# Loading of the per-head vectors moved from the setup task into the first block's preparation, in a hybrid gMLP/SSD kernel whose tasks are interleaved with Strassen matmul steps

A Trainium2 kernel in Tile, reviewed for correctness before it was run.

## The reference

~~~python
import jax, jax.numpy as jnp
from jax import lax
import numpy as np
D_MODEL = 1024
BATCH = 1
SEQ = 2048
DEPTH = 1
MIX_WIDTH = 2 * D_MODEL
CHUNK = 128
GMLP_WIDTH = MIX_WIDTH // 2
GMLP_HEADS = 8
GMLP_HEAD_DIM = GMLP_WIDTH // GMLP_HEADS
SSD_WIDTH = MIX_WIDTH - GMLP_WIDTH
SSD_HEAD_DIM = 64
SSD_HEADS = SSD_WIDTH // SSD_HEAD_DIM
SSD_GROUPS = 4
HEADS_PER_GROUP = SSD_HEADS // SSD_GROUPS
D_STATE = 128
CONV_WIDTH = 4
CONV_DIM = SSD_WIDTH + 2 * SSD_GROUPS * D_STATE
IN_COLS = 3 * GMLP_WIDTH + SSD_WIDTH + CONV_DIM + SSD_HEADS
SPLITS = (GMLP_WIDTH, 2 * GMLP_WIDTH, 3 * GMLP_WIDTH,
          3 * GMLP_WIDTH + SSD_WIDTH, 3 * GMLP_WIDTH + SSD_WIDTH + CONV_DIM)
EPS = 1e-6
DT_MIN = 1e-3
DT_MAX = 1e-1
kernel_name = "hymba_gmlp_ssd_hybrid"
def rms_norm(x, w):
    xf = x.astype(jnp.float32)
    y = xf * lax.rsqrt(jnp.mean(xf * xf, axis=-1, keepdims=True) + EPS)
    return (y * w.astype(jnp.float32)).astype(x.dtype)
def grouped_rms_norm(x, w, group_size):
    shp = x.shape
    xf = x.astype(jnp.float32).reshape(*shp[:-1], shp[-1] // group_size, group_size)
    y = xf * lax.rsqrt(jnp.mean(xf * xf, axis=-1, keepdims=True) + EPS)
    return (y.reshape(shp) * w.astype(jnp.float32)).astype(x.dtype)
def layer_norm(x, w, b):
    xf = x.astype(jnp.float32)
    mu = jnp.mean(xf, axis=-1, keepdims=True)
    xc = xf - mu
    y = xc * lax.rsqrt(jnp.mean(xc * xc, axis=-1, keepdims=True) + EPS)
    return (y * w.astype(jnp.float32) + b.astype(jnp.float32)).astype(x.dtype)
def causal_depthwise_conv(x, w, b):
    k, c = w.shape
    out = lax.conv_general_dilated(
        x, w[:, None, :].astype(x.dtype), window_strides=(1,), padding=[(k - 1, 0)],
        dimension_numbers=('NWC', 'WIO', 'NWC'), feature_group_count=c)
    return out + b.astype(x.dtype)
def spatial_gating(u, v, zg, v_norm_w, v_norm_b, ws, bs, out_norm_w):
    bsz, seq, _ = u.shape
    nc = seq // CHUNK
    vn = layer_norm(v, v_norm_w, v_norm_b).reshape(bsz, nc, CHUNK, GMLP_HEADS, GMLP_HEAD_DIM)
    causal = jnp.tril(jnp.ones((CHUNK, CHUNK), dtype=bool))
    ws_c = jnp.where(causal[None], ws, 0.0)
    s = jnp.einsum('hts,bcshd->bcthd', ws_c.astype(vn.dtype), vn) + bs.T[None, None, :, :, None]
    s = s.reshape(bsz, seq, GMLP_WIDTH)
    y = u * s * jax.nn.silu(zg)
    return grouped_rms_norm(y, out_norm_w, GMLP_HEAD_DIM)
def ssd_mixer(xbc, z, dt_raw, conv_w, conv_b, dt_bias, a_log, d_skip, norm_w):
    bsz, seq, _ = xbc.shape
    nc = seq // CHUNK
    f32 = jnp.float32
    xbc = jax.nn.silu(causal_depthwise_conv(xbc, conv_w, conv_b))
    xs, bm, cm = jnp.split(xbc, [SSD_WIDTH, SSD_WIDTH + SSD_GROUPS * D_STATE], axis=-1)
    xs = xs.astype(f32).reshape(bsz, nc, CHUNK, SSD_GROUPS, HEADS_PER_GROUP, SSD_HEAD_DIM)
    bm = bm.astype(f32).reshape(bsz, nc, CHUNK, SSD_GROUPS, D_STATE)
    cm = cm.astype(f32).reshape(bsz, nc, CHUNK, SSD_GROUPS, D_STATE)
    dt = jax.nn.softplus(dt_raw.astype(f32) + dt_bias.astype(f32))
    dt = dt.reshape(bsz, nc, CHUNK, SSD_GROUPS, HEADS_PER_GROUP)
    a = -jnp.exp(a_log.astype(f32)).reshape(SSD_GROUPS, HEADS_PER_GROUP)
    da_cs = jnp.cumsum(dt * a, axis=2)
    xdt = xs * dt[..., None]
    causal = jnp.tril(jnp.ones((CHUNK, CHUNK), dtype=bool))[None, None, :, :, None, None]
    seg = da_cs[:, :, :, None] - da_cs[:, :, None, :]
    decay = jnp.exp(jnp.where(causal, seg, -jnp.inf))
    cb = jnp.einsum('bclgn,bcsgn->bclsg', cm, bm)
    y_diag = jnp.einsum('bclsg,bclsgr,bcsgrp->bclgrp', cb, decay, xdt)
    decay_to_end = jnp.exp(da_cs[:, :, -1:] - da_cs)
    states = jnp.einsum('bclgn,bclgr,bclgrp->bcgrpn', bm, decay_to_end, xdt)
    chunk_decay = jnp.exp(da_cs[:, :, -1])
    def step(carry, inp):
        st, dec = inp
        return carry * dec[..., None, None] + st, carry
    init = jnp.zeros_like(states[:, 0])
    _, prev_states = lax.scan(step, init, (jnp.moveaxis(states, 1, 0), jnp.moveaxis(chunk_decay, 1, 0)))
    prev_states = jnp.moveaxis(prev_states, 0, 1)
    y_off = jnp.einsum('bclgn,bcgrpn,bclgr->bclgrp', cm, prev_states, jnp.exp(da_cs))
    d = d_skip.astype(f32).reshape(SSD_GROUPS, HEADS_PER_GROUP)[:, :, None]
    y = (y_diag + y_off + xs * d).reshape(bsz, seq, SSD_WIDTH).astype(z.dtype)
    return grouped_rms_norm(y * jax.nn.silu(z), norm_w, SSD_WIDTH // SSD_GROUPS)
def hybrid_layer(x, pre_w, w_in, v_norm_w, v_norm_b, ws, bs, gmlp_norm_w,
                 conv_w, conv_b, dt_bias, a_log, d_skip, ssd_norm_w, w_out, post_w):
    h = rms_norm(x, pre_w)
    proj = jnp.einsum('bld,dc->blc', h, w_in)
    u, v, zg, z, xbc, dt_raw = jnp.split(proj, SPLITS, axis=-1)
    y_a = spatial_gating(u, v, zg, v_norm_w, v_norm_b, ws, bs, gmlp_norm_w)
    y_b = ssd_mixer(xbc, z, dt_raw, conv_w, conv_b, dt_bias, a_log, d_skip, ssd_norm_w)
    mixed = jnp.einsum('blc,cd->bld', jnp.concatenate([y_a, y_b], axis=-1), w_out)
    return x + rms_norm(mixed, post_w)
def setup_inputs(seed: int = 0) -> dict:
    key = jax.random.key(seed)
    ks = jax.random.split(key, 18)
    nrm = jax.random.normal
    dt = jnp.exp(jax.random.uniform(ks[10], (DEPTH, SSD_HEADS)) * (np.log(DT_MAX) - np.log(DT_MIN)) + np.log(DT_MIN))
    return {
        "x": nrm(ks[0], (BATCH, SEQ, D_MODEL), jnp.float32),
        "pre_norm_w": 1.0 + 0.02 * nrm(ks[1], (DEPTH, D_MODEL)),
        "w_in": nrm(ks[2], (DEPTH, D_MODEL, IN_COLS)) * D_MODEL ** -0.5,
        "gmlp_v_norm_w": 1.0 + 0.02 * nrm(ks[3], (DEPTH, GMLP_WIDTH)),
        "gmlp_v_norm_b": 0.02 * nrm(ks[4], (DEPTH, GMLP_WIDTH)),
        "gmlp_ws": nrm(ks[5], (DEPTH, GMLP_HEADS, CHUNK, CHUNK)) * CHUNK ** -0.5,
        "gmlp_bs": 1.0 + 0.02 * nrm(ks[6], (DEPTH, GMLP_HEADS, CHUNK)),
        "gmlp_norm_w": 1.0 + 0.02 * nrm(ks[7], (DEPTH, GMLP_WIDTH)),
        "conv_w": nrm(ks[8], (DEPTH, CONV_WIDTH, CONV_DIM)) * CONV_WIDTH ** -0.5,
        "conv_b": 0.02 * nrm(ks[9], (DEPTH, CONV_DIM)),
        "dt_bias": dt + jnp.log(-jnp.expm1(-dt)),
        "a_log": jnp.log(jax.random.uniform(ks[11], (DEPTH, SSD_HEADS), minval=1.0, maxval=16.0)),
        "d_skip": 1.0 + 0.02 * nrm(ks[12], (DEPTH, SSD_HEADS)),
        "ssd_norm_w": 1.0 + 0.02 * nrm(ks[13], (DEPTH, SSD_WIDTH)),
        "w_out": nrm(ks[14], (DEPTH, MIX_WIDTH, D_MODEL)) * MIX_WIDTH ** -0.5,
        "post_norm_w": 1.0 + 0.02 * nrm(ks[15], (DEPTH, D_MODEL)),
    }
def reference(x, pre_norm_w, w_in, gmlp_v_norm_w, gmlp_v_norm_b, gmlp_ws, gmlp_bs, gmlp_norm_w,
              conv_w, conv_b, dt_bias, a_log, d_skip, ssd_norm_w, w_out, post_norm_w):
    h = x
    for i in range(DEPTH):
        h = hybrid_layer(h, pre_norm_w[i], w_in[i], gmlp_v_norm_w[i], gmlp_v_norm_b[i],
                         gmlp_ws[i], gmlp_bs[i], gmlp_norm_w[i], conv_w[i], conv_b[i],
                         dt_bias[i], a_log[i], d_skip[i], ssd_norm_w[i], w_out[i], post_norm_w[i])
    return h
_first_inputs = setup_inputs
def setup_inputs(seed=0):
    import zlib
    import numpy as np
    out = dict(_first_inputs(seed))
    spreads = {}
    factors = {'gmlp_v_norm_w': 8.0,
     'gmlp_v_norm_b': 8.0,
     'gmlp_bs': 8.0,
     'gmlp_norm_w': 5.762,
     'conv_b': 3.814,
     'd_skip': 8.0,
     'ssd_norm_w': 5.512,
     'post_norm_w': 4.049}
    for name, (base, spread) in spreads.items():
        noise = np.random.default_rng([zlib.crc32(name.encode()), seed]).standard_normal(out[name].shape)
        drawn = base * np.exp(spread * noise) if base else spread * noise
        out[name] = __import__('jax').numpy.asarray(drawn.astype(out[name].dtype))
    for name, factor in factors.items():
        out[name] = (out[name] * factor).astype(out[name].dtype)
    return out
_narrow_inputs = setup_inputs
def setup_inputs(seed=0):
    out = dict(_narrow_inputs(seed))
    wider = {'gmlp_v_norm_w': 8.88,
     'gmlp_v_norm_b': 8.59,
     'gmlp_bs': 9.19,
     'gmlp_norm_w': 4.62,
     'd_skip': 6.31,
     'ssd_norm_w': 4.68,
     'post_norm_w': 3.32}
    for name, times in wider.items():
        mean = out[name].mean()
        out[name] = (mean + times * (out[name] - mean)).astype(out[name].dtype)
    return out
_drawn_inputs = setup_inputs
def setup_inputs(seed=0):
    import zlib
    import numpy as np
    out = dict(_drawn_inputs(seed))
    spreads = {}
    factors = {}
    for name, (base, spread) in spreads.items():
        noise = np.random.default_rng([zlib.crc32(name.encode()), seed]).standard_normal(out[name].shape)
        drawn = base * np.exp(spread * noise) if base else spread * noise
        out[name] = __import__('jax').numpy.asarray(drawn.astype(out[name].dtype))
    for name, factor in factors.items():
        out[name] = (out[name] * factor).astype(out[name].dtype)
    return out
~~~

## The kernel before

This version read memory that it had not written, or went out of bounds:

~~~text
RuntimeError: Attempt to read data for sbuf tensor hvec_204 (id: 16) accessed memory that's uninitialized
~~~

~~~python
from contextlib import ExitStack, nullcontext
import concourse.bass as bass
import concourse.tile as tile
from concourse import mybir
from concourse.masks import make_identity, make_upper_triangular
from concourse._compat import with_exitstack
F32 = mybir.dt.float32
F32R = mybir.dt.float32r
AF = mybir.ActivationFunctionType
ALU = mybir.AluOpType
PSUM = bass.MemoryType.PSUM
DRAM = bass.MemoryType.DRAM
P = 128
T = 512
NB = 4
NT = T // P
DM = 1024
KT = DM // P
NH = 16
NG = 4
HG = NH // NG
HD = 64
GC = HG * HD
WC = 512
EPS = 1e-6
RUN = 1.36
SPACE = 2.5
LOOK_A = 2
LOOK_B = 3
PAIRS = ((2, 0), (3, 1))
PRODS = {
    "M4": ([(1, 1, 1)], [(1, 1, 0), (-1, 0, 0)]),
    "M2": ([(1, 1, 0), (1, 1, 1)], [(1, 0, 0)]),
    "M5": ([(1, 0, 0), (1, 0, 1)], [(1, 1, 1)]),
    "M3": ([(1, 0, 0)], [(1, 0, 1), (-1, 1, 1)]),
    "M1": ([(1, 0, 0), (1, 1, 1)], [(1, 0, 0), (1, 1, 1)]),
    "M7": ([(1, 0, 1), (-1, 1, 1)], [(1, 1, 0), (1, 1, 1)]),
    "M6": ([(1, 1, 0), (-1, 0, 0)], [(1, 0, 0), (1, 0, 1)]),
}
SETS = (("M4", "M2"), ("M5", "M3"), ("M1", "M7"), ("M6",))
@with_exitstack
def hybrid_kernel(ctx: ExitStack, tc: tile.TileContext, x, x_t, pre_w, w_u, w_dt,
                  v_w, v_b, ws_t, bs_t, gn_w, conv_w, conv_b, dt_bias, a_log, d_skip, sn_w,
                  post_w, out):
    nc = tc.nc
    const = ctx.enter_context(tc.tile_pool(name="const", bufs=1))
    apool = ctx.enter_context(tc.tile_pool(name="apool", bufs=3))
    bpool = ctx.enter_context(tc.tile_pool(name="bpool", bufs=5))
    rpool = ctx.enter_context(tc.tile_pool(name="rpool", bufs=6))
    gpool = ctx.enter_context(tc.tile_pool(name="gpool", bufs=31))
    qpool = ctx.enter_context(tc.tile_pool(name="qpool", bufs=24))
    sm = ctx.enter_context(tc.tile_pool(name="sm", bufs=2))
    pj = ctx.enter_context(tc.tile_pool(name="pj", bufs=6, space=PSUM))
    ps = ctx.enter_context(tc.tile_pool(name="ps", bufs=2, space=PSUM))
    dram = ctx.enter_context(tc.tile_pool(name="dram", bufs=1, space=DRAM))
    def bank(name):
        return ps.tile([P, T], F32, name=name, tag="ps")
    def gfull(name):
        return gpool.tile([P, 3 + T], F32, name=name, tag="g")
    def gt(name):
        return gfull(name)[:, 0:T]
    def qt(name):
        return qpool.tile([P, GC], F32, name=name, tag="q")
    def rt(name):
        return rpool.tile([P, 2, T], F32, name=name, tag="r")
    hd = [[dram.tile([P, 2, T], F32, name=f"hd{b}_{j}") for j in range(4)] for b in range(NB)]
    ac = [{(m, j): dram.tile([P, 2, T], F32, name=f"ac{p}{m}{j}") for m in PRODS for j in range(2)
           if len(PRODS[m][0]) > 1} for p in range(2)]
    zs_d = [dram.tile([NT, P, DM], F32, name=f"zs{b}") for b in range(NB)]
    v_d = [dram.tile([NT, P, DM], F32, name=f"vd{b}") for b in range(NB)]
    raw_d = [[dram.tile([P, NB * T], F32, name=f"raw{g}_{i}") for i in range(4)] for g in range(NG)]
    y_d = [[dram.tile([P, 2, T], F32, name=f"yd{b}_{j}") for j in range(8)] for b in range(NB)]
    po_d = [[dram.tile([NT, P, WC], F32, name=f"po{b}_{n}") for n in range(2)] for b in range(NB)]
    ident = const.tile([P, P], F32, name="ident")
    make_identity(nc, ident)
    tri = const.tile([P, P], F32, name="tri")
    make_upper_triangular(nc, tri[:, :])
    ones = const.tile([P, P], F32, name="ones")
    nc.vector.memset(ones, 1.0)
    mhalf = const.tile([P, 8], F32, name="mhalf")
    nc.vector.memset(mhalf, -0.5)
    state = [const.tile([P, GC], F32, name=f"state{g % 2}") for g in range(2)]
    pre_c = const.tile([P, KT], F32, name="pre_c")
    y_c = const.tile([P, 16], F32, name="y_c")
    cw = const.tile([P, 16, 4], F32, name="cw")
    cb = const.tile([P, 16], F32, name="cb")
    hvec = const.tile([P, 3, NH], F32, name="hvec")
    na = const.tile([P, NH], F32, name="na")
    wdt = const.tile([P, KT, NH], F32, name="wdt")
    wsT = const.tile([P, 8, P], F32, name="wsT")
    SB = const.tile([P, 8, P], F32, name="SB")
    def setup():
        for i, v in enumerate((dt_bias, a_log, d_skip)):
            nc.sync.dma_start(out=hvec[:, i, :], in_=v.partition_broadcast(P))
        nc.scalar.activation(na, hvec[:, 1, :], AF.Exp)
        nc.vector.tensor_scalar(na, na, -1.0, None, ALU.mult)
        nc.sync.dma_start(out=cw, in_=conv_w)
        nc.sync.dma_start(out=cb, in_=conv_b)
        yield 60
        nc.sync.dma_start(out=y_c[:, 0:8], in_=gn_w)
        nc.sync.dma_start(out=y_c[:, 8:16], in_=sn_w)
        nc.sync.dma_start(out=wsT, in_=ws_t)
        nc.sync.dma_start(out=SB, in_=v_b.partition_broadcast(P).rearrange("p (h d) -> p h d", h=8))
        bsT = sm.tile([P, 8], F32, name="bsT", bufs=1)
        nc.sync.dma_start(out=bsT, in_=bs_t)
        yield 20
        nc.gpsimd.tensor_tensor(wsT, wsT, tri[:, :].unsqueeze(1).broadcast_to([P, 8, P]), ALU.mult)
        yield 30
        rs_ps = bank("rs_ps")
        for h in range(8):
            nc.tensor.matmul(rs_ps[:, h * 2:h * 2 + 2], lhsT=wsT[:, h, :], rhs=ones[:, 0:2], start=True, stop=True)
        rsum = sm.tile([P, 16], F32, name="rsum", bufs=1)
        nc.vector.tensor_copy(rsum, rs_ps[:, 0:16])
        for h in range(8):
            nc.vector.tensor_scalar(SB[:, h, :], SB[:, h, :], rsum[:, 2 * h:2 * h + 1], bsT[:, h:h + 1],
                                    ALU.mult, ALU.add)
    row_w = {}
    def row_weights(src):
        t = const.tile([P, DM], F32, name="row_w")
        nc.sync.dma_start(out=t, in_=src.partition_broadcast(P))
        return t
    turn = [0]
    def two_input_engine():
        turn[0] += 1
        return nc.gpsimd if turn[0] % 3 == 0 else nc.vector
    def operand(pool, name, terms, keep=None):
        first = rt("r0")
        nc.sync.dma_start(out=first, in_=terms[0][1])
        if len(terms) > 1:
            second = rt("r1")
            nc.sync.dma_start(out=second, in_=terms[1][1])
            two_input_engine().tensor_tensor(first, first, second, ALU.add if terms[1][0] > 0 else ALU.subtract)
            if keep is not None:
                nc.sync.dma_start(out=keep, in_=first)
        w = pool.tile([P, 2, 2, T], F32R, name=name)
        nc.scalar.activation(w[:, :, 0, :], first, AF.Copy)
        two_input_engine().tensor_tensor(w[:, :, 1, :], first, w[:, :, 0, :], ALU.subtract)
        return w
    def mm3(dst, a_hi, a_lo, b_hi, b_lo, first, last):
        nc.tensor.matmul(dst, lhsT=a_hi, rhs=b_hi, start=first, stop=False, skip_group_check=True)
        nc.tensor.matmul(dst, lhsT=a_hi, rhs=b_lo, start=False, stop=False, skip_group_check=True)
        return nc.tensor.matmul(dst, lhsT=a_lo, rhs=b_hi, start=False, stop=last, skip_group_check=True)
    def rsqrt_mean(ss, n, inv, name):
        ms = sm.tile([P, n], F32, name=name + "_ms")
        nc.vector.tensor_scalar(ms, ss, inv, EPS, ALU.mult, ALU.add)
        r = sm.tile([P, n], F32, name=name + "_r")
        nc.gpsimd.tensor_tensor(r, ms, mhalf[:, 0:n], ALU.pow)
        return r
    def rsqrt_mean2(ss, n, inv, name):
        tot = sm.tile([P, n], F32, name=name + "_tot")
        nc.vector.tensor_tensor(tot, ss[:, :, 0], ss[:, :, 1], ALU.add)
        return rsqrt_mean(tot, n, inv, name)
    junk = const.tile([P, WC], mybir.dt.bfloat16, name="junk")
    def sumsq(dst, src, n):
        nc.scalar.activation(junk[:, 0:n], src, AF.Square, accum_out=dst)
    tasks = []
    now = [0.0]
    last = [-9.0]
    step_end = []
    def advance(task):
        with tc.issue_after(step_end[0]) if step_end else nullcontext():
            d = next(task[1], None)
        if d is None:
            tasks.remove(task)
        else:
            task[0] = now[0] + d
    def spawn(gen, delay=0):
        task = [now[0] + delay, gen]
        tasks.append(task)
        if delay == 0:
            advance(task)
        return task
    def run_out(task):
        while task in tasks:
            advance(task)
    def run_tasks():
        due = [t for t in tasks if t[0] <= now[0]]
        if due and now[0] >= last[0] + SPACE:
            last[0] = now[0]
            advance(min(due, key=lambda t: t[0]))
    def load_x(b):
        for c in range(NT):
            for n in range(2):
                xt = gt("xt")
                nc.sync.dma_start(out=xt, in_=x[(b * NT + c) * P:(b * NT + c + 1) * P, n * WC:(n + 1) * WC])
                yield c, n, xt
    def prep(b):
        ss = sm.tile([P, NT, 2], F32, name="x_ss")
        dg = gt("dg").rearrange("p (c n) -> p c n", c=NT)
        for c, n, xt in load_x(b):
            sumsq(ss[:, c, n:n + 1], xt, WC)
        r = rsqrt_mean2(ss, NT, 1.0 / DM, "x")
        nc.vector.tensor_tensor(dg, ident[:, :].unsqueeze(1).broadcast_to([P, NT, P]),
                                r[:, :].unsqueeze(2).broadcast_to([P, NT, P]), ALU.mult)
        if b:
            yield 0
        rp = bank("r_ps")
        nc.tensor.matmul(rp, lhsT=ones, rhs=dg.rearrange("p c n -> p (c n)"), start=True, stop=True)
        rb = gt("rb")
        nc.vector.tensor_copy(rb, rp)
        dtp = bank("dt_ps")
        for j in range(4):
            h = rt("h")
            nc.sync.dma_start(out=h, in_=x_t[b, j])
            for kk in range(2):
                k = 2 * j + kk
                nc.vector.scalar_tensor_tensor(h[:, kk, :], h[:, kk, :], pre_c[:, k:k + 1], rb, ALU.mult, ALU.mult)
            nc.sync.dma_start(out=hd[b][j], in_=h)
            for kk in range(2):
                k = 2 * j + kk
                for c in range(NT):
                    nc.tensor.matmul(dtp[:, c * NH:(c + 1) * NH], lhsT=h[:, kk, c * P:(c + 1) * P], rhs=wdt[:, k, :],
                                     start=k == 0 and c == 0, stop=k == KT - 1 and c == NT - 1, skip_group_check=True)
            if b:
                yield 0
        d = sm.tile([P, NG, NT, HG], F32, name=f"dt{b}", bufs=1)
        bias = hvec[:, 0, :].rearrange("p (g h) -> p g h", g=NG)
        for c in range(NT):
            nc.vector.tensor_tensor(d[:, :, c, :], dtp[:, c * NH:(c + 1) * NH].rearrange("p (g h) -> p g h", g=NG),
                                    bias, ALU.add)
        spawn(dt_chain(b, d), 20)
    dts = {}
    def dt_chain(b, d):
        shp = [P, NG, NT, HG]
        v1 = sm.tile(shp, F32, name="dt_v1", bufs=1)
        v2 = sm.tile(shp, F32, name="dt_v2", bufs=1)
        v3 = sm.tile(shp, F32, name="dt_v3", bufs=1)
        nc.scalar.activation(v1, d, AF.Abs)
        nc.scalar.activation(v1, v1, AF.Exp, scale=-1.0)
        nc.vector.tensor_scalar(v2, v1, 2.0, None, ALU.add)
        nc.vector.reciprocal(v2, v2)
        nc.vector.tensor_tensor(v1, v1, v2, ALU.mult)
        nc.vector.tensor_tensor(v2, v1, v1, ALU.mult)
        nc.vector.tensor_scalar(v3, v2, 1.0 / 17, None, ALU.mult)
        for n in (15, 13, 11, 9, 7, 5, 3):
            nc.vector.scalar_tensor_tensor(v3, v3, 1.0 / n, v2, ALU.add, ALU.mult)
        nc.vector.scalar_tensor_tensor(v3, v3, 1.0, v1, ALU.add, ALU.mult)
        nc.vector.tensor_scalar(v3, v3, 2.0, None, ALU.mult)
        nc.vector.scalar_tensor_tensor(d, d, 0.0, v3, ALU.max, ALU.add)
        da = v1
        na_v = na[:, :].rearrange("p (g h) -> p g h", g=NG)
        for c in range(NT):
            nc.vector.tensor_tensor(da[:, :, c, :], d[:, :, c, :], na_v, ALU.mult)
        yield 9
        n64 = NG * NT * HG
        cps = bank("cs_ps")
        da_f = da[:, :, :, :].rearrange("p g c h -> p (g c h)")
        nc.tensor.matmul(cps[:, 0:n64], lhsT=tri, rhs=da_f, start=True, stop=True)
        nc.tensor.matmul(cps[:, n64:2 * n64], lhsT=ones, rhs=da_f, start=True, stop=True)
        cs = sm.tile([P, n64], F32, name=f"cs{b}", bufs=1)
        nc.vector.tensor_copy(cs, cps[:, 0:n64])
        rest = sm.tile([P, n64], F32, name="rest", bufs=1)
        nc.vector.tensor_tensor(rest, cps[:, n64:2 * n64], cs, ALU.subtract)
        ex = sm.tile([P, 2, n64], F32, name=f"ex{b}", bufs=1)
        nc.scalar.activation(ex[:, :, :].rearrange("p a n -> p (a n)"), cps[:, 0:2 * n64], AF.Exp)
        nc.scalar.activation(rest, rest, AF.Exp)
        dte = sm.tile(shp, F32, name=f"dte{b}", bufs=1)
        nc.vector.tensor_tensor(dte, d, rest[:, :].rearrange("p (g c h) -> p g c h", g=NG, c=NT), ALU.mult)
        yield 0
        tps = bank("cst_ps")
        nc.tensor.transpose(out=tps[0:n64, 0:P], in_=cs, identity=ident)
        rows = qt("rows")[0:n64, 0:P]
        nc.vector.tensor_copy(rows, tps[0:n64, 0:P])
        scr = dram.tile([n64, P], F32, name=f"scr{b}")
        nc.sync.dma_start(out=scr, in_=rows)
        dts[b] = dict(dt=d, dte=dte, cs=cs, ex=ex, scr=scr)
    def hv(t, g, c):
        return t[:, g, c, :].unsqueeze(2).broadcast_to([P, HG, HD])
    def ev(t, i, g, c):
        o = (g * NT + c) * HG
        return t[:, i, o:o + HG].unsqueeze(2).broadcast_to([P, HG, HD])
    def h4(ap):
        return ap.rearrange("p (h d) -> p h d", h=HG)
    raw_in = set()
    def conv(b, g, res):
        for i in range(4):
            ti = (2 * g, 2 * g + 1, 8 + g, 12 + g)[i]
            raw = gfull("cv_raw")
            if b:
                nc.sync.dma_start(out=raw, in_=raw_d[g][i][:, b * T - 3:(b + 1) * T])
            else:
                nc.vector.memset(raw[:, 0:3], 0.0)
                nc.sync.dma_start(out=raw[:, 3:3 + T], in_=raw_d[g][i][:, 0:T])
            cv = gt("cv_out")
            nc.gpsimd.tensor_scalar(cv, raw[:, 0:T], cw[:, ti, 0:1], cb[:, ti:ti + 1], ALU.mult, ALU.add)
            for j in range(1, 4):
                nc.vector.scalar_tensor_tensor(cv, raw[:, j:j + T], cw[:, ti, j:j + 1], cv, ALU.mult, ALU.add)
            nc.scalar.activation(cv, cv, AF.Silu)
            res.append(cv)
            if i % 2:
                yield 2
    def ssd_stream():
        order = [(b, 0) for b in range(2)] + [(b, 0) for b in range(2, 4)] + [(b, 1) for b in range(4)]
        order = order + [(b, g + 2) for b, g in order]
        for n, (b, g) in enumerate(order):
            while not all((bb, g) in raw_in for bb in range(b + 1)):
                yield 5
            res = []
            yield from conv(b, g, res)
            yield from ssd(b, g, res)
    def ssd(b, g, res):
        x0, x1, bT, cT = res
        d = dts[b]
        def decay(c):
            o = (g * NT + c) * HG
            E = gt("E").rearrange("p (h l) -> p h l", h=HG)
            nc.sync.dma_start(out=E, in_=d["scr"][o:o + HG, :].rearrange("h l -> (h l)").partition_broadcast(P)
                              .rearrange("p (h l) -> p h l", h=HG))
            nc.vector.tensor_tensor(E, E, d["cs"][:, o:o + HG].unsqueeze(2).broadcast_to([P, HG, P]), ALU.subtract)
            nc.vector.tensor_scalar(E, E, 0.0, None, ALU.min)
            nc.scalar.activation(E, E, AF.Exp)
            return E
        def load_zs(c):
            z = qt("zs")
            nc.sync.dma_start(out=z, in_=zs_d[b][c, :, g * GC:(g + 1) * GC])
            return z
        Es = [decay(0), decay(1)]
        zs = [load_zs(0), load_zs(1)]
        xtok = []
        for half in range(2):
            tp = bank("xt_tp")
            for i, xx in enumerate((x0, x1)):
                for cc in range(2):
                    c = 2 * half + cc
                    nc.tensor.transpose(out=tp[:, cc * GC + i * P:cc * GC + (i + 1) * P],
                                        in_=xx[:, c * P:(c + 1) * P], identity=ident)
            xt = gt("xtok")
            nc.scalar.activation(xt, tp, AF.Copy)
            xtok += [xt[:, 0:GC], xt[:, GC:2 * GC]]
        yield 3
        btok = gt("btok")
        tp = bank("bt_tp")
        for c in range(NT):
            nc.tensor.transpose(out=tp[:, c * P:(c + 1) * P], in_=bT[:, c * P:(c + 1) * P], identity=ident)
        nc.scalar.activation(btok, tp, AF.Copy)
        cbp = bank("cb_ps")
        for c in range(NT):
            cs = slice(c * P, (c + 1) * P)
            nc.tensor.matmul(cbp[:, cs], lhsT=bT[:, cs], rhs=cT[:, cs], start=True, stop=True)
        cbm = gt("cbm").rearrange("p (c n) -> p c n", c=NT)
        nc.vector.tensor_tensor(cbm, cbp[:, :].rearrange("p (c n) -> p c n", c=NT),
                                tri[:, :].unsqueeze(1).broadcast_to([P, NT, P]), ALU.mult)
        ss = sm.tile([P, NT], F32, name="s_ss")
        st = state[g % 2]
        yg = []
        def operands(c):
            E = Es[c]
            nc.vector.tensor_tensor(E, E, cbm[:, c, :].unsqueeze(1).broadcast_to([P, HG, P]), ALU.mult)
            xc = h4(xtok[c])
            xdt = qt("xdt")
            nc.vector.tensor_tensor(h4(xdt[:, :]), xc, hv(d["dt"], g, c), ALU.mult)
            xde = qt("xde")
            nc.gpsimd.tensor_tensor(h4(xde[:, :]), xc, hv(d["dte"], g, c), ALU.mult)
            dsk = hvec[:, 2, g * HG:(g + 1) * HG].unsqueeze(2).broadcast_to([P, HG, HD])
            nc.gpsimd.tensor_tensor(xc, xc, dsk, ALU.mult)
            return E, xdt, xde
        ops = operands(0)
        yield 5
        for c in range(NT):
            E, xdt, xde = ops
            first = b == 0 and c == 0
            yps = bank("y_ps")
            for h in range(HG):
                nc.tensor.matmul(yps[:, h * HD:(h + 1) * HD], lhsT=E[:, h, :], rhs=xdt[:, h * HD:(h + 1) * HD],
                                 start=True, stop=True)
            if not first:
                nc.tensor.matmul(yps[:, GC:2 * GC], lhsT=cT[:, c * P:(c + 1) * P], rhs=st, start=True, stop=True)
            sps = bank("st_ps")
            nc.tensor.matmul(sps[:, 0:GC], lhsT=btok[:, c * P:(c + 1) * P], rhs=xde, start=True, stop=True)
            if first:
                nc.vector.tensor_copy(st, sps[:, 0:GC])
            else:
                nc.gpsimd.tensor_tensor(h4(st[:, :]), h4(st[:, :]), ev(d["ex"], 1, g, c), ALU.mult)
                nc.vector.tensor_tensor(st, st, sps[:, 0:GC], ALU.add)
            y = qt("y")
            nc.vector.tensor_tensor(y, yps[:, 0:GC], xtok[c], ALU.add)
            if not first:
                yo = qt("yo")
                nc.vector.tensor_tensor(h4(yo[:, :]), h4(yps[:, GC:2 * GC]), ev(d["ex"], 0, g, c), ALU.mult)
                nc.gpsimd.tensor_tensor(y, y, yo, ALU.add)
            nc.gpsimd.tensor_tensor(y, y, zs[c], ALU.mult)
            sumsq(ss[:, c:c + 1], y, GC)
            yg.append(y)
            if c + 2 < NT:
                Es.append(decay(c + 2))
                zs.append(load_zs(c + 2))
            if c + 1 < NT:
                ops = operands(c + 1)
                yield 5
        r = rsqrt_mean(ss, NT, 1.0 / GC, "s")
        for c in range(NT):
            nc.vector.tensor_scalar(yg[c], yg[c], r[:, c:c + 1], None, ALU.mult)
        yield 8
        yield from y_tiles(b, yg, 4 + g)
    def y_tiles(b, yg, j):
        for i in range(2):
            tp = bank("y_tp")
            for c in range(NT):
                nc.tensor.transpose(out=tp[:, c * P:(c + 1) * P], in_=yg[c][:, i * P:(i + 1) * P], identity=ident)
            yT = gt("yT")
            nc.scalar.activation(yT, tp, AF.Copy, scale=y_c[:, 2 * j + i:2 * j + i + 1])
            nc.sync.dma_start(out=y_d[b][j][:, i, :], in_=yT)
            if i == 0:
                yield 0
    v_mv = {}
    vst = [sm.tile([P, NT, 2, 6], F32, name=f"v_st{b}", bufs=1) for b in range(NB)]
    def v_stats(b):
        mv = sm.tile([P, NT, 2], F32, name=f"v_mv{b}", bufs=1)
        for c in range(NT):
            nc.vector.bn_aggr(mv[:, c, :], vst[b][:, c, :, :])
        ms = sm.tile([P, NT], F32, name="v_ms")
        nc.vector.tensor_scalar(ms, mv[:, :, 1], 1.0, EPS, ALU.mult, ALU.add)
        r = sm.tile([P, NT], F32, name=f"v_r{b}", bufs=1)
        nc.gpsimd.tensor_tensor(r, ms, mhalf[:, 0:NT], ALU.pow)
        v_mv[b] = mv, r
        yield 0
    gate = {}
    def spatial(b, hp):
        cols = slice(hp * GC, (hp + 1) * GC)
        mv, r = v_mv[b]
        v = []
        for c in range(NT):
            vc = qt("v")
            nc.sync.dma_start(out=vc, in_=v_d[b][c, :, cols])
            nc.vector.scalar_tensor_tensor(vc, vc, mv[:, c, 0:1], row_w["v"][:, cols], ALU.subtract, ALU.mult)
            nc.scalar.activation(vc, vc, AF.Copy, scale=r[:, c:c + 1])
            v.append(vc)
        yield 8
        yg = []
        for half in range(2):
            sps = bank("s_ps")
            for cc in range(2):
                c = 2 * half + cc
                for i in range(2):
                    h = 2 * hp + i
                    nc.tensor.matmul(sps[:, cc * 256 + i * P:cc * 256 + (i + 1) * P], lhsT=wsT[:, h, :],
                                     rhs=v[c][:, i * P:(i + 1) * P], start=True, stop=True)
            for cc in range(2):
                y = qt("y")
                nc.vector.tensor_tensor(y, sps[:, cc * 256:(cc + 1) * 256],
                                        SB[:, 2 * hp:2 * hp + 2, :].rearrange("p h d -> p (h d)"), ALU.add)
                yg.append(y)
            if half == 0:
                yield 0
        gate[b, hp] = yg
    spatial_task = {}
    g_ss = {}
    def gate_in(b, hp, c, t):
        if c == 0:
            run_out(spatial_task[b, hp])
            g_ss[b, hp] = sm.tile([P, NT, 2], F32, name="g_ss")
        y, ss = gate[b, hp][c], g_ss[b, hp]
        nc.vector.tensor_tensor(y, y, t[:, 0:GC], ALU.mult)
        sg = qt("sg")
        nc.scalar.activation(sg, t[:, GC:2 * GC], AF.Silu)
        nc.gpsimd.tensor_tensor(y, y, sg, ALU.mult)
        for i in range(2):
            sumsq(ss[:, c, i:i + 1], y[:, i * P:(i + 1) * P], P)
        if c == NT - 1:
            spawn(gate_out(b, hp), 4)
    def gate_out(b, hp):
        yg, ss = gate[b, hp], g_ss[b, hp]
        r = rsqrt_mean(ss[:, :, :].rearrange("p c i -> p (c i)"), NT * 2, 1.0 / P, "g")
        for c in range(NT):
            for i in range(2):
                nc.vector.tensor_scalar(yg[c][:, i * P:(i + 1) * P], yg[c][:, i * P:(i + 1) * P],
                                        r[:, 2 * c + i:2 * c + i + 1], None, ALU.mult)
        yield 8
        yield from y_tiles(b, yg, hp)
    def stage(t, in_psum, func=AF.Copy):
        if not in_psum and func == AF.Copy:
            return t
        s = gt("stage")
        nc.scalar.activation(s, t, func)
        return s
    def use_z(u):
        def f(b, n, c, t, in_psum):
            s = stage(t, in_psum, AF.Silu)
            nc.sync.dma_start(out=zs_d[b][c, :, n * WC:(n + 1) * WC], in_=s)
        return f
    def use_xbc(u):
        def f(b, n, i, t, in_psum):
            g = 2 * u + n
            nc.sync.dma_start(out=raw_d[g][i][:, b * T:(b + 1) * T], in_=stage(t, in_psum))
            if i == 3:
                raw_in.add((b, g))
        return f
    def use_v(u):
        done = {}
        def f(b, n, c, t, in_psum):
            s = stage(t, in_psum)
            nc.vector.bn_stats(vst[b][:, c, n, :], s)
            nc.sync.dma_start(out=v_d[b][c, :, n * WC:(n + 1) * WC], in_=s)
            done[b] = done.get(b, 0) + 1
            if done[b] == 2 * NT:
                spawn(v_stats(b))
        return f
    def use_uz(u):
        def f(b, n, c, t, in_psum):
            gate_in(b, 2 * u + n, c, t)
        return f
    def use_o0(u):
        def f(b, n, c, t, in_psum):
            nc.sync.dma_start(out=po_d[b][n][c], in_=stage(t, in_psum))
        return f
    def use_o1(u):
        o, oss = {}, {}
        def f(b, n, c, t, in_psum):
            if not row_w.get("post_in"):
                row_w["post"] = row_weights(post_w)
                row_w["post_in"] = True
            if b not in oss:
                oss[b] = sm.tile([P, NT, 2], F32, name=f"o_ss{b}", bufs=1)
            ss = oss[b]
            oc = gt("o")
            nc.sync.dma_start(out=oc, in_=po_d[b][n][c])
            (nc.vector if in_psum else two_input_engine()).tensor_tensor(oc, oc, t, ALU.add)
            sumsq(ss[:, c, n:n + 1], oc, WC)
            two_input_engine().tensor_tensor(oc, oc, row_w["post"][:, n * WC:(n + 1) * WC], ALU.mult)
            o[b, c, n] = oc
            if (b, c, 1 - n) in o:
                r = rsqrt_mean2(ss[:, c:c + 1, :], 1, 1.0 / DM, "o")
                rows = slice((b * NT + c) * P, (b * NT + c + 1) * P)
                for m in (1 - n, n):
                    h = slice(m * WC, (m + 1) * WC)
                    xr = gt("xres")
                    nc.sync.dma_start(out=xr, in_=x[rows, h])
                    nc.vector.scalar_tensor_tensor(xr, o[b, c, m], r, xr, ALU.mult, ALU.add)
                    nc.sync.dma_start(out=out[rows, h], in_=xr)
        return f
    UNITS = [("h", use_z(0), False, True), ("h", use_xbc(0), True, True), ("h", use_xbc(1), True, True),
             ("h", use_v(0), False, True), ("h", use_uz(0), False, True), ("h", use_uz(1), False, True),
             ("s", use_o0(0), False, True), ("g", use_o1(0), False, False)]
    def a_piece(kind, p, m, k, j):
        b = PAIRS[p][m]
        if kind == "h":
            return hd[b][2 * k + j]
        return y_d[b][(4 if kind == "s" else 0) + 2 * k + j]
    def make_a(u, p, name, j):
        kind, terms = UNITS[u][0], PRODS[name][0]
        if kind == "h" and u > 0 and len(terms) > 1:
            return operand(apool, "a", [(1, ac[p][name, j])])
        keep = ac[p][name, j] if kind == "h" and len(terms) > 1 else None
        return operand(apool, "a", [(s, a_piece(kind, p, m, k, j)) for s, m, k in terms], keep)
    def make_b(u, name, j):
        return operand(bpool, "b", [(s, w_u[u, k, n, j]) for s, k, n in PRODS[name][1]])
    steps = []
    for u, (_, _, _, zigzag) in enumerate(UNITS):
        if zigzag:
            order = [(p, s) for s in SETS for p in range(2)]
        else:
            order = [(p, s) for p in range(2) for s in SETS]
        for p, s in order:
            for name in s:
                for j in range(2):
                    steps.append((u, p, name, j))
    made_a, made_b = {}, {}
    looked = [0, 0]
    def b_key(i):
        u, p, name, j = steps[i]
        return (u, name, j) if UNITS[u][3] else (u, p, name, j)
    def look_ahead(i):
        while looked[0] < len(steps) and looked[0] <= i + LOOK_A:
            n = looked[0]
            made_a[n] = make_a(*steps[n])
            looked[0] += 1
        while looked[1] < len(steps) and looked[1] <= i + LOOK_B:
            n = looked[1]
            u, p, name, j = steps[n]
            if b_key(n) not in made_b:
                made_b[b_key(n)] = make_b(u, name, j)
            looked[1] += 1
    live = {}
    def after(u, p, name, c, acc):
        use = UNITS[u][1]
        m1, m2 = PAIRS[p]
        t = live.setdefault((u, p, c), {})
        if name == "M4":
            t["q"] = gt("q_c")
            nc.scalar.activation(t["q"], acc, AF.Copy)
        elif name == "M2":
            t["k"] = gt("k_c")
            nc.scalar.activation(t["k"], acc, AF.Copy)
            use(m2, 0, c, t["k"], False)
        elif name == "M5":
            nc.vector.tensor_tensor(t["q"], t["q"], acc, ALU.subtract)
        elif name == "M3":
            use(m1, 1, c, acc, True)
            nc.vector.tensor_tensor(t["k"], acc, t["k"], ALU.subtract)
            nc.gpsimd.tensor_tensor(t["k"], t["k"], t["q"], ALU.add)
        elif name == "M1":
            nc.vector.tensor_tensor(t["k"], t["k"], acc, ALU.add)
        elif name == "M7":
            nc.vector.tensor_tensor(t["q"], t["q"], acc, ALU.add)
            use(m1, 0, c, t["q"], False)
        else:
            nc.vector.tensor_tensor(t["k"], t["k"], acc, ALU.add)
            use(m2, 1, c, t["k"], False)
    WANTED = ((0, 0, 0), (1, 0, 4), (2, 1, 8), (3, 1, 12), (2, 0, 16), (3, 0, 20), (0, 1, 22), (1, 1, 24))
    nc.sync.dma_start(out=pre_c, in_=pre_w)
    nc.sync.dma_start(out=wdt, in_=w_dt)
    spawn(prep(0))
    spawn(setup())
    spawn(prep(1), 1)
    spawn(prep(2), 16)
    spawn(prep(3), 30)
    accs = {}
    starts = {}
    for i, (u, p, name, j) in enumerate(steps):
        if u not in starts:
            starts[u] = i
            if u == 1:
                spawn(ssd_stream(), 30)
            if u == 3:
                row_w["v"] = row_weights(v_w)
        for uu in (4, 5):
            for b, n, at in WANTED:
                if i == (uu * 28) + at - 2:
                    spatial_task[b, 2 * (uu - 4) + n] = spawn(spatial(b, 2 * (uu - 4) + n), 1)
        look_ahead(i)
        channels = UNITS[u][2]
        s = next(s for s in SETS if name in s)
        first = name == s[0]
        A, B = made_a.pop(i), made_b[b_key(i)]
        for c in range(NT):
            if first and j == 0:
                accs[c] = pj.tile([P, T], F32, name="acc", tag="pj")
            cs = slice(c * P, (c + 1) * P)
            for kk in range(2):
                a, b_ = A[:, kk], B[:, kk]
                st, en = first and j == 0 and kk == 0, j == 1 and kk == 1
                if channels:
                    m = mm3(accs[c], b_[:, 0, cs], b_[:, 1, cs], a[:, 0, :], a[:, 1, :], st, en)
                else:
                    m = mm3(accs[c], a[:, 0, cs], a[:, 1, cs], b_[:, 0, :], b_[:, 1, :], st, en)
            step_end[:] = [m.ins]
            now[0] += RUN
            if j == 1:
                after(u, p, name, c, accs[c])
            run_tasks()
    while tasks:
        now[0] += 2.6
        run_tasks()
def layout(inputs):
    import numpy as np
    g = {k: np.asarray(v) for k, v in inputs.items()}
    w, wo = g["w_in"][0], g["w_out"][0]
    u, v, zg, z, xbc, dt = np.split(w, [1024, 2048, 3072, 4096, 6144], axis=1)
    xs, bm, cm = np.split(xbc, [1024, 1536], axis=1)
    uz = [np.concatenate([a, c], axis=1) for a, c in zip(np.split(u, 4, 1), np.split(zg, 4, 1))]
    xb = [np.concatenate(t, axis=1) for t in zip(np.split(xs, 4, 1), np.split(bm, 4, 1), np.split(cm, 4, 1))]
    pair = lambda a, c: np.concatenate([a, c], axis=1)
    units = [z, pair(xb[0], xb[1]), pair(xb[2], xb[3]), v, pair(uz[0], uz[1]), pair(uz[2], uz[3]), wo[1024:], wo[:1024]]
    cut = lambda a: a.reshape(2, 2, 2, P, 2, WC).transpose(0, 4, 1, 3, 2, 5)
    cols = lambda a: a.reshape(-1, P).T
    xt = g["x"][0].reshape(NB, T, 4, 2, P).transpose(0, 2, 4, 3, 1)
    res = dict(
        x=g["x"][0], x_t=xt, pre_w=cols(g["pre_norm_w"][0]), w_u=np.stack([cut(a) for a in units]),
        w_dt=dt.reshape(KT, P, NH).transpose(1, 0, 2),
        v_w=g["gmlp_v_norm_w"][0], v_b=g["gmlp_v_norm_b"][0], ws_t=g["gmlp_ws"][0].transpose(2, 0, 1),
        bs_t=g["gmlp_bs"][0].T, gn_w=cols(g["gmlp_norm_w"][0]),
        conv_w=g["conv_w"][0].T.reshape(16, P, 4).transpose(1, 0, 2), conv_b=cols(g["conv_b"][0]),
        dt_bias=g["dt_bias"][0], a_log=g["a_log"][0], d_skip=g["d_skip"][0], sn_w=cols(g["ssd_norm_w"][0]),
        post_w=g["post_norm_w"][0])
    return {k: np.ascontiguousarray(a) for k, a in res.items()}
def kernel(**inputs):
    import concourse.bacc as bacc
    from concourse.bass_utils import run_bass_kernel_spmd
    arrays = layout(inputs)
    nc = bacc.Bacc("TRN2", target_bir_lowering=False, num_devices=1)
    args = {k: nc.dram_tensor(k, a.shape, mybir.dt.from_np(a.dtype), kind="ExternalInput").ap()
            for k, a in arrays.items()}
    args["out"] = nc.dram_tensor("out", arrays["x"].shape, F32, kind="ExternalOutput").ap()
    with tile.TileContext(nc, schedule_with_timeline_sim=True) as tc:
        hybrid_kernel(tc, **args)
    r = run_bass_kernel_spmd(nc, [arrays], core_ids=[0])
    return r.results[0]["out"].reshape(inputs["x"].shape)
~~~

## The change

The kernel runs all large projections as a stream of Strassen products. Side work (normalisation, dt chain, convolution, SSD scan, spatial gating) runs as generators advanced between matmul groups on a modelled clock. The first block's preparation runs in full as soon as it is spawned and needs `dt_bias`. The loads of `dt_bias`, `a_log` and `d_skip`, and the computation of `na`, therefore move into `prep(0)`, after the x tiles are requested and before the first use. Setup keeps only the constants that are needed later.

~~~diff
--- before.py
+++ after.py
@@ -89,12 +89,8 @@
     wdt = const.tile([P, KT, NH], F32, name="wdt")
     wsT = const.tile([P, 8, P], F32, name="wsT")
     SB = const.tile([P, 8, P], F32, name="SB")
     def setup():
-        for i, v in enumerate((dt_bias, a_log, d_skip)):
-            nc.sync.dma_start(out=hvec[:, i, :], in_=v.partition_broadcast(P))
-        nc.scalar.activation(na, hvec[:, 1, :], AF.Exp)
-        nc.vector.tensor_scalar(na, na, -1.0, None, ALU.mult)
         nc.sync.dma_start(out=cw, in_=conv_w)
         nc.sync.dma_start(out=cb, in_=conv_b)
         yield 60
         nc.sync.dma_start(out=y_c[:, 0:8], in_=gn_w)
@@ -188,8 +184,13 @@
         ss = sm.tile([P, NT, 2], F32, name="x_ss")
         dg = gt("dg").rearrange("p (c n) -> p c n", c=NT)
         for c, n, xt in load_x(b):
             sumsq(ss[:, c, n:n + 1], xt, WC)
+        if b == 0:
+            for i, v in enumerate((dt_bias, a_log, d_skip)):
+                nc.sync.dma_start(out=hvec[:, i, :], in_=v.partition_broadcast(P))
+            nc.scalar.activation(na, hvec[:, 1, :], AF.Exp)
+            nc.vector.tensor_scalar(na, na, -1.0, None, ALU.mult)
         r = rsqrt_mean2(ss, NT, 1.0 / DM, "x")
         nc.vector.tensor_tensor(dg, ident[:, :].unsqueeze(1).broadcast_to([P, NT, P]),
                                 r[:, :].unsqueeze(2).broadcast_to([P, NT, P]), ALU.mult)
         if b:
~~~

## The check

The check is the build for the chip, then a run in the instruction-level simulator with its race detector on. The run must end, and the outputs must be finite and agree with the reference within bounds. The ways it can end:

A. it passes
B. a data race: two accesses to the same memory (SBUF, PSUM or DRAM) that nothing orders, a PSUM bank conflict among them
C. a semaphore race: a wait that different increments can meet, or an increment or clear that is not ordered with a wait and can change what the wait sees
D. deadlock or hang: instructions wait on each other for ever, whether the build finds the cycle, the simulator stops, or the run times out
E. NaN or inf turns up in an output or on the way
F. wrong values: finite, but they differ from the reference by more than the check allows
G. a read of memory that was never written or still holds another tile's data, or an access out of bounds
H. the build refuses the kernel: no space, an operand or instruction that the hardware rules do not allow, or a check of the builder such as low-precision accumulation
I. the chip stops the program with an error

## The review, before the run

**The edited area.** `prep(0)` never yields, so `spawn(prep(0))` traces it whole before `spawn(setup())`. All three `hvec` rows and `na` are now written there, ahead of `bias = hvec[:, 0, :]`. Later readers (`dt_chain`, and `dsk` in `operands`) come after. The old uninitialised read is closed.

**Other constants.**
- `pre_c` and `wdt` are loaded before any spawn.
- `cw` and `cb` are loaded at time 0 and first read near time 184.
- `y_c`, `wsT` and `SB` are complete by about time 121. The SSD stream starts after that, and `spatial` starts near time 600.

**Task clock.** Each chunk adds `RUN` = 1.36 and each step has four chunks. `SPACE` = 2.5 allows at most one task advance every two chunks. Tile orders accesses only as traced, so each DRAM scratch tile must be written in trace order before `look_ahead` reads it.

**`hd`.**
- `hd[1][2]` is written at 9.52 and read at step 2 (10.88).
- `hd[2][3]` is written at 31.28 and read at step 7 (38.08).
- `hd[3][2]` is written at 53.04 and read at step 10 (54.4).
- `hd[3][3]` is written at 55.76 and read at step 11 (59.84).

These are tight but safe.

**`raw_d`, `zs_d`, `v_d`.** `raw_in` guards the convolution. `zs_d` is finished in unit 0. `v_mv[b]` is set before each `spatial(b, ...)`, and `gate_in` forces pending spatial work with `run_out`.

**`y_d[b][4+g]`, the place that deserves the least trust.** Unit 6 reads these tiles through `a_piece`. No `run_out` or flag like `raw_in` waits for the SSD stream; only the clock does.

- The stream starts at chunk 135. One (b, g) takes nine advances, or 31 chunks without competition. (1,2) therefore starts at chunk 414.
- From chunk 441, sixteen `spatial` tasks and sixteen `gate_out` tasks join, each with three advances. `run_tasks` picks the earliest due time, so the stream queues behind them. `run_out` saves only a few slots.
- Tracing every slot gives these starts: (2,2) at 447, (3,2) at 497, (0,3) at 565 and (1,3) at 629.
- (1,3) then runs its segments at 635, 639, 647, 657, 667, 673 and 681. Its two `y_tiles` halves run at 691 and 693.
- (2,3) finishes near 724 and (3,3) near 755.

Needs of unit 6, whose first step is 168, with `LOOK_A = 2`:
- `y_d[0][7]` is read at step 167, chunk 668. It is written by 629, so it is safe.
- `y_d[1][7]` (step 173, p=1, M4, j=1) is read by `look_ahead(171)`, chunk 684. It is written at 691 and 693, which is too late.
- `y_d[2][7]` is read at chunk 700 and written near 724, too late.
- `y_d[3][7]` is read at chunk 716 and written near 755, too late.

Even with no competition after 629, three more trips of 31 chunks end at 722, past 716. A small slip in the trace does not rescue it. The load in `operand` is traced before the store, so Tile sees only a write after a read and orders the load first. The load then takes DRAM bytes that nothing has written. The edit leaves this timeline unchanged. The earlier run stopped at `hvec` before reaching it.

**Strassen algebra.** C21=M4+M2, C12=M5+M3, C11=M1+M4-M5+M7 and C22=M1-M2+M3+M6 all come out right in `after`, including continued accumulation in one bank.

**PSUM.** Only one `prep` holds `dt_ps` at a time, so two `ps` slots suffice. `acc` uses the six `pj` slots.

**Slots and build.** The previous version built and reached the simulator. The edit adds no tile and no new kind of instruction.

**State.** `state[g % 2]` is reset at b=0, c=0, and the stream is sequential.

Chances: A 7%, B 2%, C 0.5%, D 1%, E 7%, F 2%, G 79%, H 1%, I 0.5%.
Forecast: G.

## The result

The version produced NaN or inf.

~~~text
NonfiniteError: yd1_7_159 has 131072 nan elements, 100%
~~~

## The repair

A later version passed the same check. Against the failing version:

~~~diff
--- before.py
+++ after.py
@@ -171,7 +171,7 @@
             advance(task)
     def run_tasks():
         due = [t for t in tasks if t[0] <= now[0]]
-        if due and now[0] >= last[0] + SPACE:
+        if due and now[0] >= last[0] + (SPACE if len(due) == 1 else RUN):
             last[0] = now[0]
             advance(min(due, key=lambda t: t[0]))
     def load_x(b):
@@ -289,7 +289,7 @@
             nc.scalar.activation(cv, cv, AF.Silu)
             res.append(cv)
             if i % 2:
-                yield 2
+                yield 0
     def ssd_stream():
         order = [(b, 0) for b in range(2)] + [(b, 0) for b in range(2, 4)] + [(b, 1) for b in range(4)]
         order = order + [(b, g + 2) for b, g in order]
@@ -391,8 +391,8 @@
         r = rsqrt_mean(ss, NT, 1.0 / GC, "s")
         for c in range(NT):
             nc.vector.tensor_scalar(yg[c], yg[c], r[:, c:c + 1], None, ALU.mult)
-        yield 8
-        yield from y_tiles(b, yg, 4 + g)
+        spawn(y_tiles(b, yg, 4 + g), 6)
+        yield 0
     def y_tiles(b, yg, j):
         for i in range(2):
             tp = bank("y_tp")
~~~

## Which parts matter

Each of these was run through the same check:

- only the part of the repair at lines 174 to 174 (from `if due and now[0] >= last[0] + SPACE:`) of the failing version: passed the check
- only the part of the repair at lines 292 to 292 (from `yield 2`) of the failing version: produced NaN or inf, as before
- only the part of the repair at lines 394 to 395 (from `yield 8`) of the failing version: produced NaN or inf, as before

## Why

**The fault.** The lines that cause it are outside the edit. `a_piece` hands unit 6 the tiles `y_d[b][4 + 2 * k + j]`. Nothing makes `look_ahead` wait until the SSD stream has traced the stores into them. The convolution has `raw_in`, and `gate_in` has `run_out`. `y_d` has only the modelled clock, and the line `if due and now[0] >= last[0] + SPACE:` leaves the stream too few advances on it.

**Which read comes too early.** A unit has 28 steps, so unit 6 starts at step 168.
- Its order gives M4 and M2 for `p = 0` on steps 168 to 171, then M4 for `p = 1` on steps 172 and 173.
- M4's A term is `(1, 1, 1)`, so m=1 and k=1. `PAIRS[1]` is `(3, 1)`, so b=1.
- Step 173 has j=1 and therefore reads `y_d[1][7]`.
- With `LOOK_A = 2`, that load is traced in `look_ahead(171)`, at chunk 684. The review's trace puts the two stores at chunks 691 and 693.

**Why the store is late.** With `RUN` 1.36 and `SPACE` 2.5, `run_tasks` advances at most one task every two chunks. Units 4 and 5 cover steps 112 to 167, which is 224 chunks or 112 slots. Sixteen `spatial` and sixteen `gate_out` tasks need three advances each, so 96 slots less whatever `run_out` saves. A stream trip needs nine, so few remain for it. Unhindered at 31 chunks a trip from (2,2) at 447, (1,3) would end near 571 and (3,3) near 633, both in time.

**How the message arises.** The load is traced before the store, so Tile has no earlier write to order it after and can only make the store wait for the load. The load reads DRAM that was never written, which the simulator fills with NaN. The count fits: 128 × 2 × 512 = 131072, the whole of `yd1_7`. No tile read earlier in unit 6, `y_d[0][7]` among them, is named.

**The repair.** The `run_tasks` line alone passes. With two or more tasks due, `(SPACE if len(due) == 1 else RUN)` allows an advance on every chunk, so the 112 slots become up to 224 under contention and the stream finishes in time.

The other two parts alone still gave NaN or inf, so neither is the cure, and the first does not need them.
- Changing `yield 2` to `yield 0` gains nothing when no other task is due, because advances are two chunks apart anyway. With other tasks due it moves the stream's place in the queue.
- Spawning `y_tiles` lets the next trip start sooner but lowers no slot demand. The stream then takes eight advances a trip and the spawned task two, against nine before.

The pass is real for this schedule, because the stores are now traced before the loads. It adds no guard, however. A change in step count or task delays could bring the fault back. A structural repair would advance the stream in `look_ahead` until the needed `y_d` tile is marked written (not run).

The moved `hvec` loads have nothing to do with this fault. They removed the earlier stop, and the run then reached it.

**Not settled.** The exact chunks are counted by reading. The message does not say which instruction raised it. Whether `y_d[2][7]` and `y_d[3][7]` were also late is not shown, nor whether the two other parts together would pass.

## On a chip

Yes: the load would still be ordered ahead of the store, so unit 6 would multiply whatever that DRAM held. Unless that happened to be the right data, the outputs of blocks 1 and 3, both of which take M4 for `p = 1` in `after`, would be wrong, perhaps with finite values and no error. This rests on the order of accesses in the code. The NaN belongs to the simulator's fill, and nothing shown says what a chip's DRAM would contain.

## The review in hindsight

The review named the cause, and even the tile, but chose another letter: G, with 7% on E. The deciding step was "`y_d[1][7]` (step 173, p=1, M4, j=1) is read by `look_ahead(171)`, chunk 684. It is written at 691 and 693, which is too late."

The letter went wrong after "The load then takes DRAM bytes that nothing has written." The forecast of G takes this to be reported as an uninitialised read, as the earlier `hvec` failure was. That message spoke of an "sbuf tensor". `y_d` comes from `dram.tile`, and the simulator fills unwritten memory with NaN, so the fault showed as a non-finite tile. The memory space of the tile is the visible difference between the two failures and was worth checking.

One supporting argument is weaker than it sounds. "Even with no competition after 629, three more trips of 31 chunks end at 722, past 716" bounds only `y_d[3][7]`. Without competition (1,3) would end near 660, ahead of 684, so lateness of the tile the tool named rests on the detailed slot trace.

## What to carry to other kernels

When side tasks are traced on a modelled clock, check every buffer they pass to the main stream for a guard that forces the producer's trace to come first. Tile takes the dependencies between accesses from the order in which they are traced, so a load traced before its store reads whatever the memory held before, and here no race was reported. Count advance slots against demand in the busiest stretch, because here changing the spacing between advances was enough to pass. When naming the symptom, look at the memory space: here an unwritten SBUF read was reported as uninitialised, and an unwritten DRAM tile as NaN.
